# A change to a kernel

A Trainium2 kernel in Tile. Each change is traced through the code before it is run; then its result is given, and at the end why.

## The inputs

From the reference program:

~~~python
D_MODEL = 1024
BATCH = 1
SEQ = 1024
DEPTH = 1
DEC_BATCH = 1
DEC_SEQ = 2048
PAST_LEN = 128
GRID_W = 64
N_MEM = 256
HEAD_DIM = 64
N_HEADS = 8
N_KV_HEADS = 2
ATTN_W = N_HEADS * HEAD_DIM
KV_W = N_KV_HEADS * HEAD_DIM
POOL_W = 256
POOL_WINDOWS = (2, 4, 8, 16)
POOL_GROUP = POOL_W // len(POOL_WINDOWS)
N_XHEADS = 4
XATTN_W = N_XHEADS * HEAD_DIM
MIX_W = POOL_W + ATTN_W + XATTN_W
IN_W = 2 * POOL_W + 2 * ATTN_W + 2 * KV_W + 2 * XATTN_W
Q_BLOCK = 128
ROPE_THETA = 10000.0
ROPE_PAIRS = HEAD_DIM // 4
EPS = 1e-6
kernel_name = "hybrid_pool_gqa_memory_encoder"
SPLITS = [int(i) for i in np.cumsum([POOL_W, POOL_W, ATTN_W, KV_W, KV_W, ATTN_W, XATTN_W])]
_drawn_inputs = setup_inputs
def setup_inputs(seed: int = 0) -> dict:
    key = jax.random.key(seed)
    ks = jax.random.split(key, 16)
    f32 = jnp.float32
    def gain(k, shape):
        return 1.0 + 0.02 * jax.random.normal(k, shape, f32)
    return {
        "x_prompt": jax.random.normal(ks[0], (BATCH, SEQ, D_MODEL), f32),
        "x_sample": jax.random.normal(ks[1], (DEC_BATCH, DEC_SEQ, D_MODEL), f32),
        "mem_prompt": jax.random.normal(ks[2], (BATCH, N_MEM, D_MODEL), f32),
        "mem_sample": jax.random.normal(ks[3], (DEC_BATCH, N_MEM, D_MODEL), f32),
        "norm_pre": gain(ks[4], (DEPTH, D_MODEL)),
        "norm_post": gain(ks[5], (DEPTH, D_MODEL)),
        "w_in": jax.random.normal(ks[6], (DEPTH, D_MODEL, IN_W), f32) * D_MODEL ** -0.5,
        "pool_w": jax.random.normal(ks[7], (DEPTH, len(POOL_WINDOWS), POOL_GROUP, POOL_GROUP), f32) * POOL_GROUP ** -0.5,
        "pool_scale": 1.0 + 0.1 * jax.random.normal(ks[8], (DEPTH, POOL_W), f32),
        "q_norm": gain(ks[9], (DEPTH, HEAD_DIM)),
        "k_norm": gain(ks[10], (DEPTH, HEAD_DIM)),
        "mem_norm": gain(ks[11], (DEPTH, D_MODEL)),
        "w_mem_kv": jax.random.normal(ks[12], (DEPTH, D_MODEL, 2 * XATTN_W), f32) * D_MODEL ** -0.5,
        "w_out": jax.random.normal(ks[13], (DEPTH, MIX_W, D_MODEL), f32) * MIX_W ** -0.5,
    }
def setup_inputs(seed=0):
    import zlib
    import numpy as np
    out = dict(_drawn_inputs(seed))
    spreads = {}
    factors = {'norm_pre': 2.757, 'norm_post': 3.824, 'q_norm': 8.0, 'k_norm': 8.0, 'mem_norm': 8.0}
    for name, (base, spread) in spreads.items():
        noise = np.random.default_rng([zlib.crc32(name.encode()), seed]).standard_normal(out[name].shape)
        drawn = base * np.exp(spread * noise) if base else spread * noise
        out[name] = __import__('jax').numpy.asarray(drawn.astype(out[name].dtype))
    for name, factor in factors.items():
        out[name] = (out[name] * factor).astype(out[name].dtype)
    return out
~~~

## The kernel

This version passes the check below. Parts that the changes do not touch are left out, as marked.

~~~python
from contextlib import ExitStack
import concourse.bass as bass
import concourse.tile as tile
from concourse import mybir
from concourse.masks import make_identity
F32 = mybir.dt.float32
F32R = mybir.dt.float32r
AF = mybir.ActivationFunctionType
ALU = mybir.AluOpType
AX = mybir.AxisListType
PSUM = bass.MemoryType.PSUM
DRAM = bass.MemoryType.DRAM
D = 1024
# ... lines 14 to 20 stand in the diff
    nc = tc.nc
    dram = ctx.enter_context(tc.tile_pool(name="scratch", bufs=1, space=DRAM))
    def scratch(name, shape):
        return dram.tile(shape, F32, name=name, tag=name)
    blocks = [(s, b) for s, (_, T) in enumerate(SEQS) for b in range(T // 512)]
    DQ = {}
    DQX = {}
    DG = {}
    for s, b in blocks:
        for t in range(4 * b, 4 * b + 4):
            for g in range(2):
                DQ[s, t, g] = scratch(f"dq{s}_{t}_{g}", [2, 64, 2, 2, 128])
        DQX[s, b] = scratch(f"dqx{s}_{b}", [2, 64, 4, 2, 2, 128])
        for kind in range(4):
            DG[s, b, kind] = scratch(f"dg{s}_{b}_{kind}", [128, 4, 2, 128])
    DP = [scratch(f"dp{s}", [128, 2, T]) for s, (_, T) in enumerate(SEQS)]
    DK = [scratch(f"dk{s}", [2, 2, 64, T]) for s, (_, T) in enumerate(SEQS)]
    DV = [scratch(f"dv{s}", [2, 128, T // 128, 128]) for s, (_, T) in enumerate(SEQS)]
    DKM = scratch("dkm", [2, 64, 4, 2, NMEM])
    DVM = [scratch(f"dvm{s}", [128, 2, 4, 128]) for s in range(2)]
    const = ctx.enter_context(tc.tile_pool(name="const", bufs=1))
    ident = const.tile([128, 128], F32, name="ident")
    make_identity(nc, ident)
    mhalf = const.tile([128, 8], F32, name="mhalf")
    nc.vector.memset(mhalf, -0.5)
    def rsqrt(pool, ss, n, count, tag):
        r = pool.tile([128, n], F32, name="rs", tag=tag)
        nc.vector.tensor_scalar(out=r, in0=ss, scalar1=1.0 / count, scalar2=EPS,
                                op0=ALU.mult, op1=ALU.add)
        nc.gpsimd.tensor_tensor(out=r, in0=r, in1=mhalf[:, 0:n], op=ALU.pow)
        return r
    def split(hi, lo, src):
        nc.scalar.copy(out=hi, in_=src)
        nc.vector.tensor_tensor(out=lo, in0=src, in1=hi.bitcast(F32), op=ALU.subtract)
    with ExitStack() as p1:
        one = p1.enter_context(tc.tile_pool(name="p1one", bufs=1))
        two = p1.enter_context(tc.tile_pool(name="p1two", bufs=2))
        psz = p1.enter_context(tc.tile_pool(name="psz", bufs=4, space=PSUM))
        pst = p1.enter_context(tc.tile_pool(name="pst", bufs=2, space=PSUM))
        SB = [("mem", 0, 1, 0)] + [("tok", s, 2, 2 * i) for s, (_, T) in enumerate(SEQS)
                                   for i in range(T // 1024)]
        def rows(sb, blk, i):
            kind, s, _, b0 = SB[sb]
            if kind == "mem":
                return I[("mem_prompt", "mem_sample")[i // 2]][0, 128 * (i % 2):128 * (i % 2) + 128]
            t = 512 * (b0 + blk) + 128 * i
            return I[("x_prompt", "x_sample")[s]][0, t:t + 128]
        gains = {}
        def hT_block(sb, blk):
            kind = SB[sb][0]
            if kind not in gains:
                gains[kind] = one.tile([128, D], F32, name="gain", tag="gain")
                src = I["mem_norm" if kind == "mem" else "norm_pre"]
                nc.sync.dma_start(out=gains[kind], in_=src.broadcast_to([128, D]))
            hi = two.tile([128, NC, 512], F32R, name="hT_hi", tag="hT_hi")
            lo = two.tile([128, NC, 512], F32R, name="hT_lo", tag="hT_lo")
            for i in range(4):
                x = two.tile([128, D], F32, name="x", tag="x", bufs=3)
                nc.sync.dma_start(out=x, in_=rows(sb, blk, i))
                junk = one.tile([128, D], mybir.dt.bfloat16, name="junk", tag="junk")
                ss = two.tile([128, 1], F32, name="ss", tag="ss")
                nc.scalar.activation(out=junk, in_=x, func=AF.Square, accum_out=ss)
                r = rsqrt(two, ss, 1, D, "rsx")
                nc.vector.scalar_tensor_tensor(out=x, in0=x, scalar=r[:, 0:1], in1=gains[kind],
                                               op0=ALU.mult, op1=ALU.mult)
                for half in range(2):
                    pt = pst.tile([128, 4, 128], F32, name="pt", tag="pt")
                    for c in range(4):
                        cc = 4 * half + c
                        nc.tensor.transpose(out=pt[:, c], in_=x[:, 128 * cc:128 * cc + 128],
                                            identity=ident)
                    cs = slice(4 * half, 4 * half + 4)
                    split(hi[:, cs, 128 * i:128 * i + 128], lo[:, cs, 128 * i:128 * i + 128], pt)
            return hi, lo
        def weights(src, pieces):
            n = sum(w for _, w in pieces)
            raw = one.tile([128, NC, 384], F32, name="wraw", tag="wraw")
            hi = two.tile([128, NC, 384], F32R, name="w_hi", tag="w_hi")
            lo = two.tile([128, NC, 384], F32R, name="w_lo", tag="w_lo")
            at = 0
            for start, w in pieces:
                nc.sync.dma_start(out=raw[:, :, at:at + w],
                                  in_=src[:, start:start + w].rearrange("(c p) f -> p c f", p=128))
                at += w
            split(hi[:, :, 0:n], lo[:, :, 0:n], raw[:, :, 0:n])
            return hi, lo
        def product(ps, terms):
            n = len(terms)
            for c, (sh, sl, mh, ml) in enumerate(terms):
                nc.tensor.matmul(ps, lhsT=sh, rhs=mh, start=c == 0, stop=False)
                nc.tensor.matmul(ps, lhsT=sh, rhs=ml, start=False, stop=False)
                nc.tensor.matmul(ps, lhsT=sl, rhs=mh, start=False, stop=c == n - 1)
        def natural(hT, w, i, col, width):
            ps = psz.tile([128, 512], F32, name="pz", tag="pz")
            tk = slice(128 * i, 128 * i + 128)
            product(ps[:, 0:width], [(hT[0][:, c, tk], hT[1][:, c, tk],
                                      w[0][:, c, col:col + width], w[1][:, c, col:col + width])
                                     for c in range(NC)])
            return ps[:, 0:width]
        def transposed(hT, w, col):
            ps = psz.tile([128, 512], F32, name="pz", tag="pz")
            f = slice(col, col + 128)
            product(ps, [(w[0][:, c, f], w[1][:, c, f], hT[0][:, c], hT[1][:, c]) for c in range(NC)])
            return ps
        NTT = SEQS[1][1] // 128
        def rope_tables():
            out = []
            raw = [two.tile([128, NTT, 64], F32, name="ropec", tag="ropec", bufs=1),
                   two.tile([128, NTT, 64], F32, name="ropes", tag="ropes", bufs=1)]
            for r, key in zip(raw, ("rope_c", "rope_s")):
                nc.sync.dma_start(out=r, in_=I[key].rearrange("(n p) d -> p n d", p=128))
            for key in ("k_norm", "q_norm"):
                g = one.tile([128, 2, 64], F32, name="hg", tag="hg" + key)
                nc.sync.dma_start(out=g[:, 0], in_=I[key].broadcast_to([128, 64]))
# ... lines 135 to 139 left out
                for j in range(2):
                    if key == "q_norm":
                        t = raw[j]
                    else:
                        t = one.tile([128, NTT, 64], F32, name="ropek", tag=f"ropek{j}")
                    nc.gpsimd.tensor_tensor(out=t, in0=raw[j],
                                            in1=g[:, j:j + 1].broadcast_to([128, NTT, 64]),
                                            op=ALU.mult)
                    pair.append(t)
                out.append(pair)
            return out[1], out[0]
        rope_q, rope_k = rope_tables()
        def norm_rope(ps, parts, tt):
            n = sum(h for h, _ in parts)
# ... lines 154 to 156 left out
            t1 = two.tile([128, 384], F32, name="t1", tag="t1")
            nc.scalar.copy(out=z[:, 0:w], in_=ps[:, 0:w])
            nc.scalar.activation(out=sq[:, 0:w], in_=ps[:, 0:w], func=AF.Square)
            ss = two.tile([128, 6], F32, name="ssh", tag="ssh")
            nc.vector.tensor_reduce(out=ss[:, 0:n],
                                    in_=sq[:, 0:w].rearrange("p (h d) -> p h d", d=64),
                                    axis=AX.X, op=ALU.add)
            r = rsqrt(two, ss[:, 0:n], n, 64, f"rsh{n}")
            h0 = 0
            for heads, (C, S) in parts:
                cols = slice(64 * h0, 64 * (h0 + heads))
# ... lines 168 to 185 left out
        def heads_transposed(src, npair):
            pt = pst.tile([128, 4, 128], F32, name="ptq", tag="ptq")
# ... lines 188 to 195 left out
        def group_n0(s, b, hT, w):
            for i in range(4):
                tt = 4 * b + i
                ps = natural(hT, w, i, 0, 384)
# ... lines 200 to 205 left out
        def group_n1(s, b, hT, w):
            for i in range(4):
                tt = 4 * b + i
                ps = natural(hT, w, i, 0, 384)
# ... lines 210 to 218 left out
        def pool_chunk(s, b, c, ps):
            T = SEQS[s][1]
            first, last = b == 0, 512 * (b + 1) == T
# ... lines 222 to 228 left out
            nc.scalar.copy(out=u[:, 16:528], in_=ps)
            end = L if last else L - 16
            if last:
                nc.vector.memset(u[:, 528:L], 0.0)
            s2 = one.tile([128, L], F32, name="s2", tag="s2")
            s4 = one.tile([128, L], F32, name="s4", tag="s4")
            sm = one.tile([128, L], F32, name="sm", tag="sm")
            def add(out, a, sh, lo, hi, rows_):
                nc.gpsimd.tensor_tensor(out=out[rows_, lo:hi], in0=a[rows_, lo - sh[0]:hi - sh[0]],
                                        in1=a[rows_, lo + sh[1]:hi + sh[1]], op=ALU.add)
            lo, hi = (16 if first else 8), (528 if last else end - 8)
            every, low, high = slice(0, 128), slice(0, 64), slice(64, 128)
            if c == 0:
                add(sm, u, (1, 0), lo, hi, low)
                add(s2, u, (1, 0), 1, end, high)
                add(sm, s2, (1, 1), lo, hi, high)
            else:
                add(s2, u, (1, 0), 1, end, every)
                add(s4, s2, (1, 1), 2, end - 1, every)
                add(sm, s4, (2, 2), 4, end - 3, every)
                nc.vector.tensor_copy(out=s2[high, 4:end - 3], in_=sm[high, 4:end - 3])
                add(sm, s2, (4, 4), lo, hi, high)
            if first:
                nc.gpsimd.tensor_tensor(out=sm[:, 16:24], in0=sm[:, 16:24],
                                        in1=edge[:, c, 0:8], op=ALU.mult)
            if last:
                nc.gpsimd.tensor_tensor(out=sm[:, 520:528], in0=sm[:, 520:528],
                                        in1=edge[:, c, 8:16], op=ALU.mult)
            nc.vector.scalar_tensor_tensor(out=sm[:, lo:hi], in0=sm[:, lo:hi],
                                           scalar=invw[:, c:c + 1], in1=u[:, lo:hi],
                                           op0=ALU.mult, op1=ALU.subtract)
            at = lo
            while at < hi:
                n = min(512, hi - at)
                pm = psz.tile([128, 512], F32, name="pz", tag="pz")
                nc.tensor.matmul(pm[:, 0:n], lhsT=poolw[:, c], rhs=sm[:, at:at + n],
                                 start=True, stop=True)
                nc.vector.tensor_scalar(out=s4[:, at:at + n], in0=pm[:, 0:n],
                                        scalar1=pscale[:, c:c + 1], scalar2=None, op0=ALU.mult)
                at += n
            t0 = 512 * b - 16
            nc.sync.dma_start(out=DP[s][:, c, t0 + lo:t0 + hi], in_=s4[:, lo:hi])
        def gate_chunk(s, b, kind, c, ps):
            g = two.tile([128, 512], F32, name="gst", tag="gst")
            nc.scalar.activation(out=g, in_=ps, func=AF.Silu)
            nc.sync.dma_start(out=DG[s, b, kind][:, :, c],
                              in_=g.rearrange("p (i t) -> p i t", t=128))
        def qx_chunk(s, b, c, ps):
            o = two.tile([128, 2, 512], F32R, name="qxst", tag="qxst", bufs=1)
            split(o[:, 0], o[:, 1], ps)
            for j in range(2):
                for hl in range(2):
                    nc.sync.dma_start(
                        out=DQX[s, b][hl, :, :, j, c],
                        in_=o[64 * j:64 * j + 64, hl].rearrange("d (i t) -> d i t", t=128).bitcast(F32))
# ... lines 284 to 288 left out
        def chunks_group(chunks):
            def run(s, b, hT, w):
                for k, (_, f, args) in enumerate(chunks):
                    f(s, b, *args, transposed(hT, w, 128 * k))
            pieces = []
            for col, _, _ in chunks:
                if pieces and pieces[-1][0] + pieces[-1][1] == col:
                    pieces[-1] = (pieces[-1][0], pieces[-1][1] + 128)
                else:
                    pieces.append((col, 128))
            return pieces, run
        w_in = I["w_in"][0]
        w_mem = I["w_mem_kv"][0]
        tok_groups = [(w_in, [(512, 384)], group_n0), (w_in, [(896, 384)], group_n1)]
        tok_groups += [(w_in, *chunks_group(CH[k:k + 3])) for k in range(0, 12, 3)]
        def mem_k(s, b, hT, w):
            for c in range(2):
                ps = transposed(hT, w, 128 * c)
                o = two.tile([128, 2, 512], F32R, name="qxst", tag="qxst", bufs=1)
                split(o[:, 0], o[:, 1], ps)
                for j in range(2):
                    nc.sync.dma_start(
                        out=DKM[:, :, 2 * c + j].rearrange("hl d s m -> d hl (s m)"),
                        in_=o[64 * j:64 * j + 64].bitcast(F32))
        def mem_v(s, b, hT, w):
            for i in range(4):
                ps = natural(hT, w, i, 0, 256).rearrange("p (h d) -> p h d", d=64)
                vst = two.tile([128, 4, 2, 64], F32R, name="vmst", tag="vmst", bufs=1)
                split(vst[:, :, 0], vst[:, :, 1], ps)
                nc.sync.dma_start(out=DVM[i // 2][:, i % 2],
                                  in_=vst.rearrange("p h hl d -> p h (hl d)").bitcast(F32))
        mem_groups = [(w_mem, [(0, 256)], mem_k), (w_mem, [(256, 256)], mem_v)]
        cur = [hT_block(0, 0)]
        nxt_w = weights(w_mem, mem_groups[0][1])
        poolw = one.tile([128, 2, 128], F32, name="poolw")
        nc.vector.memset(poolw, 0.0)
        pscale = one.tile([128, 2], F32, name="pscale")
        invw = one.tile([128, 2], F32, name="invw")
        edge = one.tile([128, 2, 16], F32, name="edge")
        nc.sync.dma_start(out=edge, in_=I["pool_edge"])
        for g in range(4):
            p = slice(64 * (g % 2), 64 * (g % 2) + 64)
            nc.sync.dma_start(out=poolw[p, g // 2, 64 * (g % 2):64 * (g % 2) + 64],
                              in_=I["pool_w"][0, g])
            nc.vector.memset(invw[p, g // 2:g // 2 + 1], 1.0 / WINDOWS[g])
        nc.sync.dma_start(out=pscale, in_=I["pool_scale"][0].rearrange("(c p) -> p c", p=128))
        for sb, (kind, s, nb, b0) in enumerate(SB):
            groups = mem_groups if kind == "mem" else tok_groups
            nxt = []
            for gi, (src, pieces, run) in enumerate(groups):
                w = nxt_w
                if gi + 1 < len(groups):
                    nxt_w = weights(groups[gi + 1][0], groups[gi + 1][1])
                elif sb + 1 < len(SB):
                    nxt_w = weights(tok_groups[0][0], tok_groups[0][1])
                final = gi + 1 == len(groups)
                for blk in range(nb):
                    if kind == "mem" and gi == 0 and blk == 0:
                        nxt.append(hT_block(sb + 1, 0))
                    run(s, b0 + blk, cur[blk], w)
                    if final and sb + 1 < len(SB) and len(nxt) < SB[sb + 1][2]:
                        nxt.append(hT_block(sb + 1, len(nxt)))
            cur = nxt
    with ExitStack() as p2:
        one = p2.enter_context(tc.tile_pool(name="p2one", bufs=1))
        two = p2.enter_context(tc.tile_pool(name="p2two", bufs=2))
        pss = p2.enter_context(tc.tile_pool(name="pss", bufs=2, space=PSUM))
# ... lines 356 to 486 stand in the diff
                if n == 2:
                    lowest = two.tile([128, 4], F32, name="lowest", tag="lowest")
                    nc.vector.tensor_tensor(out=lowest, in0=self.nb[:, :, 0], in1=self.nb[:, :, 1], op=ALU.min)
                    nc.vector.tensor_tensor(out=f, in0=lowest.unsqueeze(2).broadcast_to([128, 4, 2]),
                                            in1=self.nb, op=ALU.subtract)
                    nc.scalar.activation(out=f, in_=f, func=AF.Exp)
                    nc.vector.tensor_tensor(out=self.zs, in0=self.zs, in1=f, op=ALU.mult)
                    nc.vector.tensor_tensor(out=rz, in0=self.zs[:, :, 0], in1=self.zs[:, :, 1], op=ALU.add)
                    nc.vector.reciprocal(out=rz, in_=rz)
# ... lines 496 to 598 stand in the diff
    import numpy as np
    T = SEQS[1][1]
    freqs = np.power(np.float32(10000.0), -np.arange(16, dtype=np.float32) / np.float32(16))
    t = np.arange(T)
    row = (t // 64).astype(np.float32)[:, None] * freqs
    col = (t % 64).astype(np.float32)[:, None] * freqs
    c = np.concatenate([np.cos(row), np.cos(row), np.cos(col), np.cos(col)], axis=1)
    s = np.concatenate([-np.sin(row), np.sin(row), -np.sin(col), np.sin(col)], axis=1)
    edge = np.ones((128, 2, 16), np.float32)
    for g, w in enumerate(WINDOWS):
        p = slice(64 * (g % 2), 64 * (g % 2) + 64)
        for i in range(8):
            edge[p, g // 2, i] = w / (i + w - w // 2 - max(0, i - w // 2))
            e = i - 8
            edge[p, g // 2, 8 + i] = w / (min(0, e + w - w // 2) - (e - w // 2))
    return {"rope_c": c.astype(np.float32), "rope_s": s.astype(np.float32), "pool_edge": edge}
def kernel(**inputs):
    import numpy as np
    import concourse.bacc as bacc
    from concourse.bass_utils import run_bass_kernel_spmd
    nc = bacc.Bacc("TRN2", target_bir_lowering=False, num_devices=1)
    arrays = {n: np.ascontiguousarray(inputs[n]) for n in _INS}
    arrays.update(_shape_constants())
# ... lines 622 to 628 stand in the diff
~~~

## The check

Each version is built for the chip and then run in the instruction-level simulator with its race detector on. The run must end, and the outputs must be finite and agree with the reference within bounds. A version can fail by a data race, a semaphore race, a deadlock, NaN or inf, wrong values, a read of memory that it has not written, or a refusal by the build. The simulator fills memory that was never written with NaN and refuses most reads of bytes that still belong to an earlier tile. Tile gives a tile its slot at its first write; tiles of one tag take their slots in the order in which the code first writes them, while other ready work may be reordered; a deadlock over slots is found when the kernel is built.

## Change 1, to the kernel above

~~~diff
--- before.py
+++ after.py
@@ -14,7 +14,6 @@
 NC = D // 128
 EPS = 1e-6
 NMEM = 256
-PBUFS = 8
 SEQS = (("prompt", 1024), ("sample", 2048))
 WINDOWS = (2, 4, 8, 16)
 def encoder(ctx, tc, I, O):
@@ -356,131 +355,122 @@
         pst = p2.enter_context(tc.tile_pool(name="pst2", bufs=2, space=PSUM))
         psa = p2.enter_context(tc.tile_pool(name="psa", bufs=1, space=PSUM))
         pso = p2.enter_context(tc.tile_pool(name="pso", bufs=1, space=PSUM))
-        class Seq:
-            pass
-        def load_seq(s):
-            q = Seq()
-            q.s, q.T = s, SEQS[s][1]
-            q.nk = q.T // 128
-            q.K, q.V = [], []
-            for g in range(2):
-                k = one.tile([128, 2048], F32R, name="K", tag=f"K{g}")
-                v = one.tile([128, 16, 128], F32R, name="V", tag=f"V{g}")
-                kd = DK[s][g].rearrange("hl d t -> (hl d) t")
-                for a in range(0, q.T, 1024):
+        K, V = {}, {}
+        def load_K(s, kind):
+            if kind == 2:
+                k = one.tile([128, 4, NMEM], F32R, name="KM", tag="KM")
+                nc.sync.dma_start(out=k.bitcast(F32),
+                                  in_=DKM[:, :, :, s].rearrange("hl d h m -> (hl d) h m"))
+            else:
+                k = one.tile([128, 2048], F32R, name="K", tag=f"K{kind}")
+                kd = DK[s][kind].rearrange("hl d t -> (hl d) t")
+                for a in range(0, SEQS[s][1], 1024):
                     nc.sync.dma_start(out=k[:, a:a + 1024].bitcast(F32), in_=kd[:, a:a + 1024])
-                for a in range(0, q.nk, 8):
-                    nc.sync.dma_start(out=v[:, a:a + 8].bitcast(F32), in_=DV[s][g][:, a:a + 8])
-                q.K.append(k)
-                q.V.append(v)
-            q.KM = one.tile([128, 4, NMEM], F32R, name="KM", tag="KM")
-            nc.sync.dma_start(out=q.KM.bitcast(F32), in_=DKM[:, :, :, s].rearrange("hl d h m -> (hl d) h m"))
-            q.VM = one.tile([128, 2, 4, 128], F32R, name="VM", tag="VM")
-            nc.sync.dma_start(out=q.VM.bitcast(F32), in_=DVM[s])
-            return q
-        seqs = {1: load_seq(1)}
+            K[s, kind] = k
+        def load_V(s, kind):
+            if kind == 2:
+                v = one.tile([128, 2, 4, 128], F32R, name="VM", tag="VM")
+                nc.sync.dma_start(out=v.bitcast(F32), in_=DVM[s])
+            else:
+                v = one.tile([128, 16, 128], F32R, name="V", tag=f"V{kind}")
+                for a in range(0, SEQS[s][1] // 128, 8):
+                    nc.sync.dma_start(out=v[:, a:a + 8].bitcast(F32), in_=DV[s][kind][:, a:a + 8])
+            V[s, kind] = v
         npost = one.tile([128, D], F32, name="npost")
         nc.sync.dma_start(out=npost, in_=I["norm_post"].broadcast_to([128, D]))
         wo_hi = one.tile([128, NC, D], F32R, name="wo_hi")
         wo_lo = one.tile([128, NC, D], F32R, name="wo_lo")
-        def load_w_out():
-            for c in range(NC):
-                raw = two.tile([128, D], F32, name="y", tag="y", bufs=1)
-                nc.sync.dma_start(out=raw, in_=I["w_out"][0, 128 * c:128 * c + 128])
-                split(wo_hi[:, c], wo_lo[:, c], raw)
+        def load_w_out(c):
+            raw = two.tile([128, D], F32, name="y", tag="y", bufs=1)
+            nc.sync.dma_start(out=raw, in_=I["w_out"][0, 128 * c:128 * c + 128])
+            split(wo_hi[:, c], wo_lo[:, c], raw)
         class Group:
             def __init__(self, s, t, kind):
                 self.s, self.t, self.kind = s, t, kind
                 self.parts = 1 if kind == 2 else SEQS[s][1] // 1024
-                self.nk = 2 if kind == 2 else 8
+                self.chunks = 2 if kind == 2 else 8
+                self.pieces = 1 if kind == 2 else 4
+                self.P, self.T = {}, {}
             def load(self):
                 s, t = self.s, self.t
+                if (s, self.kind) not in K:
+                    load_K(s, self.kind)
                 self.qa = two.tile([128, 2, 2, 128], F32R, name="qa", tag="qa")
                 self.qb = two.tile([64, 2, 2, 128], F32R, name="qb", tag="qb")
                 src = DQX[s, t // 4][:, :, t % 4] if self.kind == 2 else DQ[s, t, self.kind]
                 for h in range(2):
                     nc.sync.dma_start(out=self.qa[64 * h:64 * h + 64].bitcast(F32), in_=src[0])
                 nc.sync.dma_start(out=self.qb.bitcast(F32), in_=src[1])
+                self.nb = two.tile([128, 4, 2], F32, name="nb", tag="nb", bufs=4)
+                self.zs = two.tile([128, 4, 2], F32, name="zs", tag="zs", bufs=4)
+            def load_late(self):
+                s, t = self.s, self.t
+                if (s, self.kind) not in V:
+                    load_V(s, self.kind)
                 self.gate = two.tile([128, 2, 128], F32, name="gate", tag="gate")
                 nc.sync.dma_start(out=self.gate, in_=DG[s, t // 4, 1 + self.kind][:, t % 4])
-                self.P = {}
-                self.nb = two.tile([128, 4, 2], F32, name="nb", tag="nb", bufs=3)
-                self.zs = two.tile([128, 4, 2], F32, name="zs", tag="zs", bufs=3)
-                self.o = two.tile([128, 2, 2, 128], F32, name="o", tag="o")
-            def qk(self, o, h, K):
-                nc.tensor.matmul(o, lhsT=self.qa[:, h % 2, h // 2], rhs=K, start=True, stop=False)
-                nc.tensor.matmul(o, lhsT=self.qb[:, h % 2, h // 2], rhs=K[0:64], start=False, stop=True)
-            def exp(self, P, S, h, a):
-                nc.scalar.activation(out=P, in_=S, func=AF.Exp, scale=0.125, bias=self.nb[:, h, a:a + 1],
-                                     accum_out=self.zs[:, h, a:a + 1])
-                self.P[h, a] = P
-            def new_S(self):
-                return (pss.tile([128, 1024], F32, name="S", tag="S"),
-                        two.tile([128, 1024], F32, name="P", tag="P", bufs=PBUFS))
-            def scores(self, a):
-                q = seqs[self.s]
-                def memory():
-                    S, P = self.new_S()
+            def scores(self, a, h):
+                S = pss.tile([128, 1024], F32, name="S", tag="S")
+                k = K[self.s, self.kind]
+                def qk(o, h, k):
+                    nc.tensor.matmul(o, lhsT=self.qa[:, h % 2, h // 2], rhs=k, start=True, stop=False)
+                    nc.tensor.matmul(o, lhsT=self.qb[:, h % 2, h // 2], rhs=k[0:64], start=False, stop=True)
+                if self.kind == 2:
+                    for g in range(4):
+                        qk(S[:, 256 * g:256 * g + 256], g, k[:, g])
+                    nb, Sv = self.nb[:, :, 0], S.rearrange("p (h k) -> p h k", h=4)
+                else:
+                    for b in range(2):
+                        at = 1024 * a + 512 * b
+                        qk(S[:, 512 * b:512 * b + 512], h, k[:, at:at + 512])
+                    nb, Sv = self.nb[:, h, a:a + 1], S
+                nc.vector.tensor_reduce(out=nb, in_=Sv, axis=AX.X, op=ALU.max)
+                nc.vector.tensor_scalar(out=nb, in0=nb, scalar1=-0.125, scalar2=None, op0=ALU.mult)
+                self.S = S
+            def exp(self, a, h):
+                P = two.tile([128, 1024], F32, name="P", tag="P", bufs=8)
+                w = NMEM if self.kind == 2 else 1024
+                for g in range(4) if self.kind == 2 else (h,):
+                    k = slice(g * w, g * w + w) if self.kind == 2 else slice(0, w)
+                    nc.scalar.activation(out=P[:, k], in_=self.S[:, k], func=AF.Exp, scale=0.125,
+                                         bias=self.nb[:, g, a:a + 1], accum_out=self.zs[:, g, a:a + 1])
+                    self.P[a, g] = P[:, k]
+            def weights_T(self, a, k):
+                pt = pst.tile([128, 512], F32, name="pt2", tag="pt2")
+                for h in range(4):
+                    nc.tensor.transpose(out=pt[:, 128 * h:128 * h + 128],
+                                        in_=self.P[a, h][:, 128 * k:128 * k + 128], identity=ident)
+                hi = two.tile([128, 512], F32R, name="pT_hi", tag="pT_hi", bufs=3)
+                lo = two.tile([128, 512], F32R, name="pT_lo", tag="pT_lo", bufs=3)
+                split(hi, lo, pt)
+                self.T[a, k] = hi, lo
+            def values(self, a, k):
+                if k == 0:
+                    self.acc = psa.tile([128, 512], F32, name="acc", tag="acc")
+                acc, last = self.acc, self.chunks - 1
+                v = V[self.s, self.kind]
+                for x, P in enumerate(self.T.pop((a, k))):
+                    if self.kind < 2:
+                        nc.tensor.matmul(acc, lhsT=v[:, 8 * a + k], rhs=P, start=(k, x) == (0, 0),
+                                         stop=(k, x) == (last, 1))
+                        continue
                     for h in range(4):
-                        self.qk(S[:, 256 * h:256 * h + 256], h, q.KM[:, h])
-                    nc.vector.tensor_reduce(out=self.nb[:, :, 0], in_=S.rearrange("p (h k) -> p h k", h=4),
-                                            axis=AX.X, op=ALU.max)
-                    nc.vector.tensor_scalar(out=self.nb[:, :, 0], in0=self.nb[:, :, 0], scalar1=-0.125,
-                                            scalar2=None, op0=ALU.mult)
-                    for h in range(4):
-                        k = slice(256 * h, 256 * h + 256)
-                        self.exp(P[:, k], S[:, k], h, 0)
-                def head(h):
-                    S, P = self.new_S()
-                    for b in range(2):
-                        k = 1024 * a + 512 * b
-                        self.qk(S[:, 512 * b:512 * b + 512], h, q.K[self.kind][:, k:k + 512])
-                    nb = self.nb[:, h, a:a + 1]
-                    nc.vector.tensor_reduce(out=nb, in_=S, axis=AX.X, op=ALU.max)
-                    nc.vector.tensor_scalar(out=nb, in0=nb, scalar1=-0.125, scalar2=None, op0=ALU.mult)
-                    self.exp(P, S, h, a)
-                if self.kind == 2:
-                    return [memory]
-                return [lambda h=h: head(h) for h in range(4)]
-            def values(self, a):
-                q = seqs[self.s]
-                n = self.nk
-                box = []
-                def chunk(k):
-                    if k == 0:
-                        box.append(psa.tile([128, 512], F32, name="acc", tag="acc"))
-                    acc = box[0]
-                    pt = pst.tile([128, 512], F32, name="pt2", tag="pt2")
-                    for h in range(4):
-                        nc.tensor.transpose(out=pt[:, 128 * h:128 * h + 128],
-                                            in_=self.P[h, a][:, 128 * k:128 * k + 128],
-                                            identity=ident)
-                    hi = two.tile([128, 512], F32R, name="pT_hi", tag="pT_hi")
-                    lo = two.tile([128, 512], F32R, name="pT_lo", tag="pT_lo")
-                    split(hi, lo, pt)
-                    if self.kind < 2:
-                        V = q.V[self.kind][:, n * a + k]
-                        nc.tensor.matmul(acc, lhsT=V, rhs=hi, start=k == 0, stop=False)
-                        nc.tensor.matmul(acc, lhsT=V, rhs=lo, start=False, stop=k == n - 1)
-                    else:
-                        for x, P in enumerate((hi, lo)):
-                            for h in range(4):
-                                c = slice(128 * h, 128 * h + 128)
-                                nc.tensor.matmul(acc[:, c], lhsT=q.VM[:, k, h], rhs=P[:, c],
-                                                 start=(k, x, h) == (0, 0, 0),
-                                                 stop=(k, x, h) == (n - 1, 1, 3))
-                    if k == n - 1:
-                        t0 = two.tile([64, 512], F32, name="tmp0", tag="tmp0", bufs=1)
-                        t1 = two.tile([64, 512], F32, name="tmp1", tag="tmp1", bufs=1)
-                        nc.scalar.copy(out=t0, in_=acc[0:64])
-                        nc.scalar.copy(out=t1, in_=acc[64:128])
-                        v = "d (c j t) -> d c j t"
-                        for j in range(2):
-                            nc.gpsimd.tensor_tensor(out=self.o[64 * j:64 * j + 64, a],
-                                                    in0=t0.rearrange(v, c=2, j=2)[:, :, j],
-                                                    in1=t1.rearrange(v, c=2, j=2)[:, :, j], op=ALU.add)
-                return [lambda k=k: chunk(k) for k in range(n)]
-            def finish(self, mix):
+                        c = slice(128 * h, 128 * h + 128)
+                        nc.tensor.matmul(acc[:, c], lhsT=v[:, k, h], rhs=P[:, c],
+                                         start=(k, x, h) == (0, 0, 0), stop=(k, x, h) == (last, 1, 3))
+            def sums_out(self, a):
+                if a == 0:
+                    self.o = two.tile([128, 2, 2, 128], F32, name="o", tag="o")
+                t0 = two.tile([64, 512], F32, name="tmp0", tag="tmp0", bufs=1)
+                t1 = two.tile([64, 512], F32, name="tmp1", tag="tmp1", bufs=1)
+                nc.scalar.copy(out=t0, in_=self.acc[0:64])
+                nc.vector.tensor_copy(out=t1, in_=self.acc[64:128])
+                v = "d (c j t) -> d c j t"
+                for j in range(2):
+                    nc.gpsimd.tensor_tensor(out=self.o[64 * j:64 * j + 64, a],
+                                            in0=t0.rearrange(v, c=2, j=2)[:, :, j],
+                                            in1=t1.rearrange(v, c=2, j=2)[:, :, j], op=ALU.add)
+            def weigh(self):
                 n = self.parts
                 f = two.tile([128, 4, 2], F32, name="f", tag="f")
                 rz = two.tile([128, 4], F32, name="rz", tag="rz")
@@ -496,103 +486,144 @@
                 else:
                     nc.vector.memset(f, 1.0)
                     nc.vector.reciprocal(out=rz, in_=self.zs[:, :, 0])
-                zb = two.tile([128, 2, 4, 64], F32, name="zb", tag="zb", bufs=1)
+                self.zb = two.tile([128, 2, 4, 64], F32, name="zb", tag="zb", bufs=1)
+                for a in range(n):
+                    nc.gpsimd.tensor_tensor(out=self.zb[:, a], in0=f[:, :, a:a + 1].broadcast_to([128, 4, 64]),
+                                            in1=rz.unsqueeze(2).broadcast_to([128, 4, 64]), op=ALU.mult)
+            def gates(self):
+                n = self.parts
                 pb = pst.tile([128, 512], F32, name="pt2", tag="pt2")
                 for a in range(n):
-                    nc.gpsimd.tensor_tensor(out=zb[:, a], in0=f[:, :, a:a + 1].broadcast_to([128, 4, 64]),
-                                            in1=rz.unsqueeze(2).broadcast_to([128, 4, 64]), op=ALU.mult)
                     for c in range(2):
                         at = 256 * a + 128 * c
                         nc.tensor.transpose(out=pb[:, at:at + 128],
-                                            in_=zb[:, a, 2 * c:2 * c + 2].rearrange("p h d -> p (h d)"),
+                                            in_=self.zb[:, a, 2 * c:2 * c + 2].rearrange("p h d -> p (h d)"),
                                             identity=ident)
-                gz = two.tile([128, 2, 2, 128], F32, name="gz", tag="gz", bufs=1)
-                nc.vector.tensor_tensor(out=gz[:, 0:n],
+                self.gz = two.tile([128, 2, 2, 128], F32, name="gz", tag="gz", bufs=1)
+                nc.vector.tensor_tensor(out=self.gz[:, 0:n],
                                         in0=pb[:, 0:256 * n].rearrange("p (a c t) -> p a c t", a=n, c=2),
                                         in1=self.gate.unsqueeze(1).broadcast_to([128, n, 2, 128]), op=ALU.mult)
-                nc.gpsimd.tensor_tensor(out=self.o[:, 0:n], in0=self.o[:, 0:n], in1=gz[:, 0:n], op=ALU.mult)
-                if n == 2:
-                    nc.gpsimd.tensor_tensor(out=self.o[:, 0], in0=self.o[:, 0], in1=self.o[:, 1], op=ALU.add)
-                store_mix(mix, 2 + 2 * self.kind, self.o[:, 0])
-        def store_mix(mix, c, o):
-            nc.scalar.copy(out=mix[0][:, c:c + 2], in_=o)
-            nc.gpsimd.tensor_tensor(out=mix[1][:, c:c + 2], in0=o,
-                                    in1=mix[0][:, c:c + 2].bitcast(F32), op=ALU.subtract)
-        def new_mix(s, t):
-            mix = (two.tile([128, NC, 128], F32R, name="mix_hi", tag="mix_hi"),
-                   two.tile([128, NC, 128], F32R, name="mix_lo", tag="mix_lo"))
-            pg = two.tile([128, 2, 128], F32, name="pg", tag="pg", bufs=1)
-            pp = two.tile([128, 2, 128], F32, name="pp", tag="pp", bufs=1)
-            nc.sync.dma_start(out=pg, in_=DG[s, t // 4, 0][:, t % 4])
-            nc.sync.dma_start(out=pp, in_=DP[s][:, :, 128 * t:128 * t + 128])
-            nc.gpsimd.tensor_tensor(out=pp, in0=pp, in1=pg, op=ALU.mult)
-            store_mix(mix, 0, pp)
-            return mix
-        def project(s, t, mix):
-            x = two.tile([128, D], F32, name="xr", tag="xr", bufs=1)
-            nc.sync.dma_start(out=x, in_=I[("x_prompt", "x_sample")[s]][0, 128 * t:128 * t + 128])
-            y = two.tile([128, D], F32, name="y", tag="y", bufs=1)
-            ss = two.tile([128, 2], F32, name="ssy", tag="ssy")
-            box = []
-            def piece(h, c):
+            def mix_out(self, mix):
+                o, c = self.o, 2 + 2 * self.kind
+                if self.parts == 2:
+                    nc.gpsimd.tensor_tensor(out=o, in0=o, in1=self.gz, op=ALU.mult)
+                    store_mix(mix, c, o[:, 0], o[:, 1], ALU.add)
+                else:
+                    store_mix(mix, c, o[:, 0], self.gz[:, 0], ALU.mult)
+        def store_mix(mix, c, a, b, op):
+            hi, lo = mix[0][:, c:c + 2], mix[1][:, c:c + 2]
+            nc.gpsimd.tensor_tensor(out=hi, in0=a, in1=b, op=op)
+            nc.gpsimd.tensor_tensor(out=a, in0=a, in1=b, op=op)
+            nc.gpsimd.tensor_tensor(out=lo, in0=a, in1=hi.bitcast(F32), op=ALU.subtract)
+        class Output:
+            def __init__(self, s, t):
+                self.s, self.t = s, t
+                self.mix = (two.tile([128, NC, 128], F32R, name="mix_hi", tag="mix_hi"),
+                            two.tile([128, NC, 128], F32R, name="mix_lo", tag="mix_lo"))
+                pg = two.tile([128, 2, 128], F32, name="pg", tag="pg", bufs=1)
+                pp = two.tile([128, 2, 128], F32, name="pp", tag="pp", bufs=1)
+                nc.sync.dma_start(out=pg, in_=DG[s, t // 4, 0][:, t % 4])
+                nc.sync.dma_start(out=pp, in_=DP[s][:, :, 128 * t:128 * t + 128])
+                store_mix(self.mix, 0, pp, pg, ALU.mult)
+            def start(self):
+                s, t = self.s, self.t
+                self.x = two.tile([128, D], F32, name="xr", tag="xr", bufs=1)
+                nc.sync.dma_start(out=self.x, in_=I[("x_prompt", "x_sample")[s]][0, 128 * t:128 * t + 128])
+                self.y = two.tile([128, D], F32, name="y", tag="y", bufs=1)
+                self.ss = two.tile([128, 2], F32, name="ssy", tag="ssy")
+            def piece(self, h, c):
+                if (h, c) == (0, 0):
+                    self.start()
                 if c == 0:
-                    box.append(pso.tile([128, 512], F32, name="py", tag="py"))
-                ps = box[h]
+                    self.ps = pso.tile([128, 512], F32, name="py", tag="py")
+                ps, mix = self.ps, self.mix
                 cols = slice(512 * h, 512 * h + 512)
                 nc.tensor.matmul(ps, lhsT=mix[0][:, c], rhs=wo_hi[:, c, cols], start=c == 0, stop=False)
                 nc.tensor.matmul(ps, lhsT=mix[0][:, c], rhs=wo_lo[:, c, cols], start=False, stop=False)
                 nc.tensor.matmul(ps, lhsT=mix[1][:, c], rhs=wo_hi[:, c, cols], start=False,
                                  stop=c == NC - 1)
-                if c < NC - 1:
-                    return
+            def half_out(self, h):
+                cols = slice(512 * h, 512 * h + 512)
                 junk = one.tile([128, 512], mybir.dt.bfloat16, name="junk2", tag="junk2")
-                nc.scalar.copy(out=y[:, cols], in_=ps)
-                nc.scalar.activation(out=junk, in_=y[:, cols], func=AF.Square, accum_out=ss[:, h:h + 1])
-                if h == 1:
-                    s1 = two.tile([128, 1], F32, name="s1", tag="s1")
-                    nc.vector.tensor_tensor(out=s1, in0=ss[:, 0:1], in1=ss[:, 1:2], op=ALU.add)
-                    r = rsqrt(two, s1, 1, D, "rsy")
-                    nc.vector.scalar_tensor_tensor(out=y, in0=y, scalar=r[:, 0:1], in1=npost,
-                                                   op0=ALU.mult, op1=ALU.mult)
-                    nc.gpsimd.tensor_tensor(out=x, in0=x, in1=y, op=ALU.add)
-                    nc.sync.dma_start(out=O[("y_prompt", "y_sample")[s]][0, 128 * t:128 * t + 128], in_=x)
-            return [lambda h=h, c=c: piece(h, c) for h in range(2) for c in range(NC)]
+                nc.scalar.copy(out=self.y[:, cols], in_=self.ps)
+                nc.scalar.activation(out=junk, in_=self.y[:, cols], func=AF.Square,
+                                     accum_out=self.ss[:, h:h + 1])
+            def norm(self):
+                s1 = two.tile([128, 1], F32, name="s1", tag="s1")
+                nc.vector.tensor_tensor(out=s1, in0=self.ss[:, 0:1], in1=self.ss[:, 1:2], op=ALU.add)
+                self.r = rsqrt(two, s1, 1, D, "rsy")
+            def out(self):
+                s, t, x, y = self.s, self.t, self.x, self.y
+                nc.vector.scalar_tensor_tensor(out=y, in0=y, scalar=self.r[:, 0:1], in1=npost,
+                                               op0=ALU.mult, op1=ALU.mult)
+                nc.gpsimd.tensor_tensor(out=x, in0=x, in1=y, op=ALU.add)
+                nc.sync.dma_start(out=O[("y_prompt", "y_sample")[s]][0, 128 * t:128 * t + 128], in_=x)
         groups = [Group(s, t, kind) for s in (1, 0) for t in range(SEQS[s][1] // 128) for kind in range(3)]
-        steps = [(g, a) for g in groups for a in range(g.parts)]
-        def begin(step):
-            g, a = step
-            if g.s not in seqs:
-                seqs[g.s] = load_seq(g.s)
-            if a == 0:
-                g.load()
-            return g.scores(a)
-        for piece in begin(steps[0]):
-            piece()
-        load_w_out()
-        filler = []
-        for i, (g, a) in enumerate(steps):
-            if g.kind == 0 and a == 0:
-                mix = new_mix(g.s, g.t)
-            nxt = steps[i + 1] if i + 1 < len(steps) else None
-            ahead = begin(nxt) if nxt and nxt[0].s == g.s else []
-            values = g.values(a)
-            n = len(values)
-            per = -(-len(filler) // n) if g.kind == 2 else 1
-            for k in range(n):
-                for piece in ahead[k * len(ahead) // n:(k + 1) * len(ahead) // n]:
-                    piece()
-                values[k]()
-                for _ in range(min(per, len(filler))):
-                    filler.pop(0)()
-            if a == g.parts - 1:
-                g.finish(mix)
-            if nxt and nxt[0].s != g.s:
-                for piece in begin(nxt):
-                    piece()
-            if g.kind == 2:
-                filler += project(g.s, g.t, mix)
-        for piece in filler:
-            piece()
+        chunks = [(g, a, k) for g in groups for a in range(g.parts) for k in range(g.chunks)]
+        pieces = [(g, a, h) for g in groups for a in range(g.parts) for h in range(g.pieces)]
+        LEAD, LAG = 4, 2
+        later = {}
+        def at(slot, f, *args):
+            later.setdefault(slot, []).append(lambda: f(*args))
+        def scores(p):
+            g, a, h = pieces[p]
+            if (a, h) == (0, 0):
+                n = groups.index(g)
+                for m in ((0, 1) if n == 0 else (n + 1,)):
+                    if m < len(groups):
+                        groups[m].load()
+            g.scores(a, h)
+        groups[0].load_late()
+        mixes = {}
+        fill = []
+        order = {mybir.EngineType.PE, mybir.EngineType.Activation, mybir.EngineType.DVE,
+                 mybir.EngineType.Pool}
+        with tc.manual_schedule(engines=order):
+            for p in range(LEAD):
+                scores(p)
+                pieces[p][0].exp(*pieces[p][1:])
+            for c in range(NC):
+                at(2 + 3 * c, load_w_out, c)
+            slot = 0
+            while slot < len(chunks) + LAG or later or fill:
+                p = slot // 2 + LEAD
+                if slot % 2 == 0 and p < len(pieces):
+                    scores(p)
+                if slot < len(chunks):
+                    g, a, k = chunks[slot]
+                    if (a, k) == (0, 0):
+                        n = groups.index(g)
+                        if n + 1 < len(groups):
+                            groups[n + 1].load_late()
+                        if g.kind == 0:
+                            mixes[g.s, g.t] = Output(g.s, g.t)
+                    if k == 0 and a == g.parts - 1:
+                        g.weigh()
+                        at(slot + (2 if g.kind == 2 else 5), g.gates)
+                    g.weights_T(a, k)
+                if slot % 2 == 1 and p < len(pieces):
+                    pieces[p][0].exp(*pieces[p][1:])
+                for f in later.pop(slot, ()):
+                    f()
+                if fill and (slot % 2 == 1 or fill[0][0].s == 0):
+                    y, h, c = fill.pop(0)
+                    y.piece(h, c)
+                    if c == NC - 1:
+                        at(slot + 1, y.half_out, h)
+                        if h == 1:
+                            at(slot + 2, y.norm)
+                            at(slot + 5, y.out)
+                if 0 <= slot - LAG < len(chunks):
+                    g, a, k = chunks[slot - LAG]
+                    g.values(a, k)
+                    if k == g.chunks - 1:
+                        g.sums_out(a)
+                        if a == g.parts - 1:
+                            y = mixes[g.s, g.t]
+                            at(slot + 1, g.mix_out, y.mix)
+                            if g.kind == 2:
+                                at(slot + 2, fill.extend, [(y, h, c) for h in range(2) for c in range(NC)])
+                slot += 1
 _INS = ("x_prompt", "x_sample", "mem_prompt", "mem_sample", "norm_pre", "norm_post", "w_in", "pool_w",
         "pool_scale", "q_norm", "k_norm", "mem_norm", "w_mem_kv", "w_out")
 def _shape_constants():
@@ -622,7 +653,7 @@
     I = {n: nc.dram_tensor(n, a.shape, mybir.dt.from_np(a.dtype), kind="ExternalInput").ap()
          for n, a in arrays.items()}
     O = {"y_" + n: nc.dram_tensor("y_" + n, (1, T, D), F32, kind="ExternalOutput").ap() for n, T in SEQS}
-    with tile.TileContext(nc) as tc, ExitStack() as ctx:
+    with tile.TileContext(nc, schedule_with_timeline_sim=True) as tc, ExitStack() as ctx:
         encoder(ctx, tc, I, O)
     r = run_bass_kernel_spmd(nc, [arrays], core_ids=[0])
     return tuple(r.results[0]["y_" + n] for n, _ in SEQS)
~~~

### Trace

1. Diff, in order.
- `PBUFS` goes; P is written with `bufs=8`.
- `load_seq` becomes `load_K` and `load_V`, per sequence and kind, with tags K0, K1, KM, V0, V1, VM.
- `load_w_out(c)` does one chunk through tag `y`.
- `Group` is cut into `load`, `load_late`, `scores`, `exp`, `weights_T`, `values`, `sums_out`, `weigh`, `gates` and `mix_out`. `nb` and `zs` get 4 bufs, `pT_hi` and `pT_lo` get 3, and `zb` and `gz` keep 1.
- `store_mix` moves wholly to GpSimd. `Output` holds the mix tiles (tags `mix_hi` and `mix_lo`, pool default 2) and the projection.
- The driver becomes a slot loop inside `tc.manual_schedule(engines=order)` for PE, Activation, DVE and Pool. `TileContext` gains `schedule_with_timeline_sim=True`.

2. PSUM. S takes 2 banks by 2 bufs, `pt2` takes 2, `acc` 1 and `py` 1, which is 8 of 8, each a whole bank or two. Each `acc` group opens with one `start` at (0, 0) or (0, 0, 0). The kind 2 groups use disjoint columns, and the Trainium skill's PSUM page has later columns overwrite where the bit is clear. That holds.

3. Does P run out? Each piece owns two slots: 4 pieces for 8 chunks, or 1 piece for 2. Piece p is exponentiated in slot 2(p-4)+1 = 2p-7. A part starting at piece p0 is read from slot 2p0 on and needs piece p0+3, written in slot 2p0-1. Buffer p reuses p-8, last read by slot 2(p-8)+7 = 2p-9 at the latest. The prologue supplies pieces 0 to 3. Eight buffers suffice.

4. S: `self.S` is set by `scores` on an even slot and read by `exp` on the next odd slot, with no other `scores` between. `qa` and `qb` for group n+1 are loaded at group n's first score and displace n-1, whose scores are already issued. `pT` with LAG 2 has three pairs live: slot j writes one and slot j+2 consumes it after writing j+2's, so 3 bufs fit.

5. New operands. `store_mix` runs on GpSimd with SBUF tiles only. `t1` is copied from `acc[64:128]` by VectorE with one PSUM input, output to SBUF fp32. `gates` has one PSUM input, `pb`. `mix_out` reads `self.gz`, written in `gates`. No illegal operand appears.

6. `w_out`: chunks are loaded at slots 2, 5, ..., 23. The first `piece` is later: sample tile 0 ends at chunk 33, its `values` runs in slot 35, `fill.extend` in slot 37. All of `wo_hi` and `wo_lo` are written first.

7. With instruction order fixed on four engines, every one-deep tag has to be checked for a write placed before the last read of its predecessor.
- `zb` in the prompt: kind 2 starting at slot s has `gates` at s+2, and the next group's `weigh` comes first in slot s+2. Pool waits for PE's transposes of that slot, which need the old `zb`, already written. PE does not need the blocked Pool instruction, so no loop arises from this alone.
- `gz`: kind 2's `gates` and kind 1's `mix_out` share slot s+2, `gates` first. DVE waits for Pool's `mix_out`. Pool gets there once PE has done its transposes, which precede the DVE write. This also drains, provided nothing else holds Pool.

8. What can hold Pool? `Output.__init__` calls `store_mix(self.mix, 0, pp, pg, ALU.mult)`, whose first instruction is the first write of a `mix_hi` tile. Two slots exist, so output m needs output m-2's last reader, `piece(1, 7)`, to finish on PE.

9. Sample tiles. One tile is 16+16+2 = 34 slots. Tile 0 extends `fill` in slot 37. The condition `slot % 2 == 1 or fill[0][0].s == 0` pops only on odd slots for s = 1, giving 16 pieces at 37, 39, ..., 67. Tile 2's `Output` is created in slot 68. The fit is exact and holds. Tile 14 starts at 476 and its chunks end at 509; it extends at 513 and its pieces run 513 to 543. Tile 15 starts at 510.

10. The change of sequence. Sample takes slots 0 to 543. Prompt tile 0 starts at 544 and takes sample 14's mix slot, last read in slot 543: closed. Sample 15's last chunk is 543, its `values` runs in 545 and `fill` is extended in 547. Its pieces have s = 1, so they still go only on odd slots: 547, 549, ..., 577. A prompt tile is shorter: `parts` is 1, so 8+8+2 = 18 slots. Prompt tile 1 starts at 562, and its `Output` wants sample 15's `mix_hi` slot, whose last reader stands in slot 577.

11. Is that only a stall, as in step 7? Pool stops in slot 562 at the first `store_mix` instruction. Behind it in Pool's order, in the same slot, is `g.weigh()` for prompt tile 1, kind 0 (`k == 0 and a == g.parts - 1`), whose `nc.gpsimd.tensor_tensor(out=self.zb[:, a], ...)` fills `zb`. `at(slot + 5, g.gates)` puts the PE transposes that read this `zb` in slot 567. PE cannot pass slot 567 before Pool runs that write. PE's `piece(1, 7)` of sample 15 is in slot 577, behind them. Pool waits for PE 577, PE 577 stands behind PE 567, and PE 567 waits for Pool's `weigh`. This is a cycle.

12. Could reordering break it? `order` contains both PE and Pool, so the text order stands on both engines, whatever the DMA queues do. A second chain gives the same result. `sums_out` in slot 563 (last chunk of prompt tile 0) fills `tmp0` and `tmp1`, each `bufs=1`, and their release needs Pool additions behind the blocked write. The next `sums_out`, in slot 571, then cannot drain `acc` (one buffer), so the following group's first `values`, in slot 572, holds PE before 577. The backlog also persists: prompt 0's pieces run 578 to 593 while prompt tile 2 wants its slot at 580.

13. Remaining places. `nb` and `zs` with 4 bufs: `exp` runs 4 pieces ahead, at most two groups. `y` and `xr` are each one deep: `out` comes 5 slots after `piece(1, 7)`. For sample, slot 67 leads to `out` at 72, and the next first piece is at 71, ahead of it in order. Its `start` only allocates and loads x on the DMA queue; the first `y` write is `half_out(0)`, 15 slots later. This closes.

14. Weighing. Spaces, operands and the sample phase hold. The cycle over `mix_hi` at slots 562, 567 and 577 follows from loop constants and fixed engine order, so it is met on every schedule, before any output can be compared. The remaining doubt is whether `manual_schedule` binds the order as its arguments suggest. The forecast is a deadlock over slots, found while the kernel is built.

Verdict before the run: it deadlocks (chance of passing: 7 in 100).

### Result

The version deadlocked.

~~~text
DeadlockException: Deadlock detected!
Tile pg_18883 (needed by I-18885, InstDMACopy from kernel.py::525) is waiting for a slot of tag 'pg' (without tag= or offset=, a tile's tag is its name) of pool 'p2two' (bufs=1); all of that tag's slots are held by pg_18436.
Tile pp_18884 (needed by I-18886, InstDMACopy from kernel.py::526) is waiting for a slot of tag 'pp' (without tag= or offset=, a tile's tag is its name) of pool 'p2two' (bufs=1); all of that tag's slots are held by pp_18437.
Tile xr_18827 (needed by I-18828, InstDMACopy from kernel.py::531) is waiting for a slot of tag 'xr' (without tag= or offset=, a tile's tag is its name) of pool 'p2two' (bufs=1); all of that tag's slots are held by xr_18100.
Tile gate_18432 (needed by I-18433, InstDMACopy from kernel.py::411) is waiting for a slot of tag 'gate' (without tag= or offset=, a tile's tag is its name) of pool 'p2two' (bufs=2); all of that tag's slots are held by gate_18206, gate_18376.
Tile qa_18619 (needed by I-18621, InstDMACopy from kernel.py::402) is waiting for a slot of tag 'qa' (without tag= or offset=, a tile's tag is its name) of pool 'p2two' (bufs=2); all of that tag's slots are held by qa_18251, qa_18418.
Tile qb_18620 (needed by I-18623, InstDMACopy from kernel.py::403) is waiting for a slot of tag 'qb' (without tag= or offset=, a tile's tag is its name) of pool 'p2two' (bufs=2); all of that tag's slots are held by qb_18252, qb_18419.
Tile mix_hi_18434 (needed by I-18440, InstTensorTensor from kernel.py::515) is waiting for a slot of tag 'mix_hi' (without tag= or offset=, a tile's tag is its name) of pool 'p2two' (bufs=2); all of that tag's slots are held by mix_hi_17226, mix_hi_17991.
Tile gz_18461 (needed by I-18462, InstTensorTensor from kernel.py::503) is waiting for a slot of tag 'gz' (without tag= or offset=, a tile's tag is its name) of pool 'p2two' (bufs=1); all of that tag's slots are held by gz_18328.
[cut]
~~~

## Trying a fix

Steps 10 and 11 found this: mix_hi_18434 belongs to prompt tile 1 (slot 562); holders 17226 and 17991 are sample 15 and prompt 0. The pop test reads the queued tile's sequence, not the running one. Pace must follow `g.s`. The message is cut.

~~~diff
--- before.py
+++ after.py
@@ -606,5 +606,5 @@
                 for f in later.pop(slot, ()):
                     f()
-                if fill and (slot % 2 == 1 or fill[0][0].s == 0):
+                if fill and (slot % 2 == 1 or g.s == 0):
                     y, h, c = fill.pop(0)
                     y.piece(h, c)
~~~

Sample 15's pieces now run 547 to 562, prompt 0's 565 to 580, so each last reader shares a slot with the `Output` that wants its buffer. Pool waits there, but PE reaches the piece needing only `zb` from slot 560 and transposes already supplied. Later tiles repeat this every 18 slots. The margin is nil, and a race or wrong value that the deadlock hid may show; passing is still likelier. Chance of passing: 82 in 100.

The patched version passed the check.

The run confirms the patched pace: the build finds no slot deadlock and the whole check passes; it was not run on a chip. The patch cures the fault. It keeps both buffers and the fixed order, and gives up only the half-rate spreading of sample 15's pieces over the prompt's slots. A third `mix_hi` and `mix_lo` buffer would be another place, but its space was not tested.

## Why change 1 failed

The deciding rule is slot reuse under fixed engine order: a write that waits for a slot holds everything behind it on its engine, so the old tile's last reader must not stand behind any of that. It follows from the code, and the message confirms the waits. Before the change, instructions were not tied to text order, and `per = -(-len(filler) // n) if g.kind == 2 else 1` emptied the filler before the next tile but one called `new_mix`.

On a chip. The build stops while the instructions are being ordered, so no program exists and nothing reaches a chip.

The trace in hindsight. The forecast was right, with the right cause. Steps 10 and 11 decided it, and they hold. Step 11's edge at slot 567 is real, but PE likely stops sooner: step 7 let `gz` drain only "provided nothing else holds Pool", and the blocked `store_mix` does hold it, ahead of the `mix_out` in slot 562 that would free `gz`. In the patched version Pool waits in slot 562 only for that slot's own `piece(1, 7)`, which PE can reach, and the backlog at 580 is gone. The result settles step 14's doubt whether `manual_schedule` binds the order.

To carry over. When a hand-ordered software pipeline changes its period (here 34 to 18 slots per tile), recount at the change whether the old backlog's last read of each rotating buffer can be reached before the write that reuses it has to go ahead. Check also which tile the pacing test looks at.
